# A change to a kernel

A Trainium2 kernel in raw Bass. Each change is traced through the code before it is run; then its result is given, and at the end why.

## The inputs

From the reference program:

~~~python
D_MODEL = 1024
BATCH = 1
SEQ = 256
DEPTH = 1
MEM_LEN = 256
RMS_EPS = 1e-6
SB_HEADS = 16
SB_HEAD_DIM = 64
SB_WIDTH = SB_HEADS * SB_HEAD_DIM
SB_BLOCK = 128
SSM_EXPAND = 2
SSM_INNER = SSM_EXPAND * D_MODEL
SSM_HEAD_DIM = 64
SSM_HEADS = SSM_INNER // SSM_HEAD_DIM
SSM_GROUPS = 4
SSM_STATE = 128
SSM_CONV = 4
SSM_CHUNK = 128
SSM_CONV_DIM = SSM_INNER + 2 * SSM_GROUPS * SSM_STATE
XA_HEADS = 4
XA_HEAD_DIM = D_MODEL // XA_HEADS
FFN_HIDDEN = ((8 * D_MODEL + 767) // 768) * 256
IN_SIZES = (SB_WIDTH, SB_WIDTH, SB_WIDTH, SSM_INNER, SSM_CONV_DIM, SSM_HEADS, D_MODEL, D_MODEL)
IN_WIDTH = 3 * SB_WIDTH + SSM_INNER + SSM_CONV_DIM + SSM_HEADS + 2 * D_MODEL
DEPTH_2 = 2
N_MIXERS = 3
HEAD_DIM = 64
N_MIX_HEADS = 12
MIX_WIDTH = N_MIX_HEADS * HEAD_DIM
N_MEM_HEADS = 4
MEM_WIDTH = N_MEM_HEADS * HEAD_DIM
OUT_WIDTH = MIX_WIDTH + MEM_WIDTH
Q_BLOCK = 128
MLA_Q_RANK = 256
MLA_KV_RANK = 128
MLA_NOPE_DIM = 64
MLA_ROPE_DIM = 32
MLA_V_DIM = 64
ROPE_THETA = 10000.0
def setup_inputs(seed=0):
    out = dict(first_inputs(seed))
    for name, value in second_inputs(seed + 1).items():
        if name != "x":
            out[name + "_2"] = value
    return out
def setup_inputs(seed=0):
    import zlib
    import numpy as np
    out = dict(_drawn_inputs(seed))
    spreads = {}
    factors = {'conv_b': 5.692,
     'g_ssm_norm': 3.977,
     'g_post_mix': 3.158,
     'g_pre_xa': 4.147,
     'g_mem': 2.731,
     'g_post_xa': 3.94,
     'g_pre_ffn': 3.745,
     'g_post_ffn': 5.345,
     'norm_mix_2': 3.481,
     'mem_norm_2': 8.0,
     'mem_q_gain_2': 8.0,
     'mem_k_gain_2': 8.0,
     'fox_q_gain_2': 8.0,
     'fox_k_gain_2': 8.0,
     'mla_qa_norm_2': 8.0,
     'mla_kva_norm_2': 5.242,
     'mla_q_gain_2': 8.0,
     'mla_k_gain_2': 8.0,
     'ffn_conv_b_2': 8.0}
    for name, (base, spread) in spreads.items():
        noise = np.random.default_rng([zlib.crc32(name.encode()), seed]).standard_normal(out[name].shape)
        drawn = base * np.exp(spread * noise) if base else spread * noise
        out[name] = jnp.asarray(drawn.astype(out[name].dtype))
    for name, factor in factors.items():
        out[name] = (out[name] * factor).astype(out[name].dtype)
    return out
~~~

## The kernel

This version passes the check below. Parts that the changes do not touch are left out, as marked.

~~~python
from contextlib import ExitStack
import math
import concourse.bass as bass
from concourse import mybir
F32 = mybir.dt.float32
F32R = mybir.dt.float32r
I32 = mybir.dt.int32
ALU = mybir.AluOpType
ACT = mybir.ActivationFunctionType
AX = mybir.AxisListType.X
P = 128
SEQ = 256
MT = SEQ // P
# ... lines 14 to 18 left out
NEG = -1.0e30
SB_HEADS, SB_DIM = 16, 64
STICK = SB_HEADS // 2
SSM_INNER, SSM_HEADS, SSM_HD, SSM_GROUPS, SSM_STATE = 2048, 32, 64, 4, 128
XBC = SSM_INNER + 2 * SSM_GROUPS * SSM_STATE
GH = SSM_HEADS // SSM_GROUPS
# ... lines 25 to 36 left out
MEM_W = MEM_HEADS * HD
# ... lines 38 to 42 left out
Q_RANK, KV_RANK, ROPE = 256, 128, 32
QK = HD + ROPE
# ... lines 45 to 70 left out
    def at(self, *key):
        assert key not in self.counts, (self.name, key)
        self.n += 1
        self.counts[key] = self.n * self.unit
        return self.sem, self.unit
    def by(self, *key):
        return self.sem, self.unit if self.known is None else self.known[key]
class Kernel:
# ... lines 79 to 84 left out
    def memory(self):
        nc = self.nc
        self.top = -(-nc.sbuf_base // 64) * 64
# ... lines 88 to 90 left out
        self.X_both = self.sb("x", [P, 2, KD, SEQ], F32R)
        self.X = [self.X_both[:, part, :, :] for part in range(2)]
        x_lo_at = self.top - 4 * KD * SEQ
        y_hi_at = self.top
        self.Y = [self.sb(n, [P, 2 * KD, SEQ], F32R) for n in ("y_hi", "y_lo")]
        y_lo_at = self.top - 8 * KD * SEQ
        self.res = self.sb("res", [P, MT, D])
        self.ident, self.ones, self.upto, self.beyond, self.neg_from, self.neg_ones, self.strict, self.causal = (
            self.sb(name, [P, P]) for name in ("ident", "ones", "upto", "beyond", "neg_from", "neg_ones", "strict", "causal"))
        self.half_neg = self.sb("half_neg", [P, 64])
        self.cols = self.sb("cols", [P, 5 * P])
        self.small = self.sb("small", [P, 16])
        self.diag_at = self.top
        self.diag = self.sb("diag", [P, 2, MT, P])
        self.squares = self.sb("squares", [P, 16])
        self.parts = self.sb("norm_parts", [P, 20])
        self.head_cols = self.sb("head_cols", [P, 16])
        self.bcast = self.sb("bcast", [P, 4, 32])
# ... lines 109 to 111 left out
        self.memory_kv_at = self.top
        self.memory_kv = self.sb("memory_kv", [P, MT, 2 * MEM_W])
        self.memory_rstd = self.sb("memory_rstd", [P, MT, MEM_HEADS])
        self.psum_a, self.psum_b, self.psum_c = (
            self.ctx.enter_context(nc.psum_tensor(n, [P, w], F32)) for n, w in (("psum_a", 1024), ("psum_b", 1024), ("psum_c", 2048)))
        self.stage = self.put("stage", [P, 5, P], y_hi_at)
# ... lines 118 to 124 stand in the diff
        self.b_n = self.put("b_n", [P, 2, P], y_hi_at + 14336)
        self.normed_rows = self.put("normed_rows", [P, MT, D], y_hi_at + half)
        self.junk_rows = self.put("junk_rows", [P, MT, D], y_lo_at + half)
        at = self.top = -(-self.top // 128) * 128
# ... lines 129 to 135 left out
        self.dts = self.put("dts", [P, 5, MT, SSM_HEADS], at + 32768)
        self.conv = self.put("conv", [P, 2, 4, SEQ], at + 34048)
        self.cb = self.put("cb", [P, 2, MT, P], self.diag_at)
        self.late = self.put("late", [P, 2, GW], self.memory_kv_at)
# ... lines 140 to 166 left out
        self.cum_rows = self.put("fox_cum_rows", [P, SEQ], at + 37440, F32R)
# ... lines 168 to 187 left out
        self.lat_rope_t = self.put("mla_rope_t", [P, 2, 2, SEQ], at + 31232)
        self.q_raw = self.put("mla_queries_raw", [P, MT, 4 * ROPE], at + 35328)
        self.lat_prob = self.put("mla_prob", [P, 2, 2, 512], x_hi_at)
        self.lat_prob_t = self.put("mla_prob_t", [P, 2, 512], x_lo_at)
        self.lat_sq_rows = self.put("mla_squares", [P, MT, 4 * QK + SEQ], y_hi_at + half + 3072)
        self.rotated = self.put("mla_rotated", [P, MT, 4, 64], y_lo_at + half + 3072)
        self.lat_rows = self.put("mla_latent_rows", [P, MT, Q_RANK + KV_RANK], y_lo_at + half + 5120)
        self.top = at + 42240
    def sb(self, name, shape, dt=F32):
        tensor = self.nc.alloc_sbuf_tensor_at(name, shape, dt, offset=self.top)
        self.top += -(-4 * math.prod(shape[1:]) // 32) * 32
        return tensor
    def put(self, name, shape, offset, dt=F32):
        return self.nc.alloc_sbuf_tensor_at(name, shape, dt, offset=offset)
    def weights(self):
# ... lines 203 to 284 left out
        self.before = {name: UNITS[j - 2] for j, (name, _) in enumerate(UNITS) if j >= 2}
        del self.before["fmq"], self.before["fvf"]
        self.col_of, at = {}, 0
# ... lines 288 to 292 left out
    def semaphores(self, known):
        def new(name, unit=1):
            s = Signal(self.nc, self.ctx, name, known, unit)
            self.signals.append(s)
            return s
# ... lines 298 to 301 left out
        self.rounded, self.split, self.used = new("rounded"), new("split"), new("used")
        self.arrived_first = new("arrived_first", 16)
        self.rounded_part, self.split_part = new("rounded_part"), new("split_part")
        self.masks, self.cols_turned, self.cols_in, self.scaled_gains = (new(n) for n in ("masks", "cols_turned", "cols_in", "scaled_gains"))
        self.out_act, self.out_dve = new("out_act"), new("out_dve")
        (self.norm_sq_act, self.norm_sq_dve, self.norm_mean, self.norm_root, self.scaled_act, self.scaled_dve, self.turned, self.hi_made,
         self.lo_made) = (new(n) for n in ("norm_sq_act", "norm_sq_dve", "norm_mean", "norm_root", "norm_scaled_act", "norm_scaled_dve", "turned",
                                           "hi_made", "lo_made"))
        self.part_made, self.norm_part, self.post_part = new("part_made"), new("norm_part"), new("post_part")
        self.res_added, self.post_sq_act, self.post_gain_dve, self.post_sums, self.post_mean, self.post_root = (
            new(n) for n in ("res_added", "post_sq_act", "post_gain_dve", "post_sums", "post_mean", "post_root"))
        (self.stick_z, self.stick_min, self.stick_exp, self.stick_ln, self.stick_max, self.stick_logs, self.stick_s, self.stick_wt,
         self.stick_wm, self.stick_o, self.stick_hi, self.stick_lo) = (new("stick_" + n) for n in (
             "z", "min", "exp", "ln", "max", "logs", "s", "wt", "wm", "o", "hi", "lo"))
        self.dt_act, self.dt_dve, self.conv_act, self.conv_dve, self.conv_silu, self.xs_turned, self.xs_act, self.xs_dve = (
# ... lines 317 to 326 stand in the diff
        self.gate_made = new("gate_made")
        self.merge_made, self.merge_hi, self.merge_lo = (new("merge_" + n) for n in ("made", "hi", "lo"))
        self.rot_step, self.rot_made = new("rot_step"), new("rot_made")
        self.qk_in_v, self.rope_step_pool = new("sm_qk_in_v"), new("hd_rope_pool")
        (self.qk_turned, self.qk_in, self.scored, self.masked, self.peaked, self.peak_in, self.exped, self.inverse, self.normed,
         self.p_turned, self.p_in, self.weighed, self.o_hi, self.o_lo) = (new("sm_" + n) for n in (
# ... lines 333 to 360 left out
def sync_program(k):
# ... lines 362 to 364 left out
    for p, (key, parts) in enumerate(k.pieces):
# ... lines 366 to 368 left out
        if p == 0:
            _, nk, n, src = parts[0]
            dst = k.raw[:, s, 0:nk * n].rearrange("p (k n) -> p k n", n=n)
            sp.dma_start(dst[:, 0:2, :], src[:, 0:2, :]).then_inc(*k.arrived_first.at())
            sp.dma_start(dst[:, 2:4, :], src[:, 2:4, :]).then_inc(*k.arrived[s].at(*key, 0))
            continue
        for off, nk, n, src in parts:
            dst = k.raw[:, s, 0:nk * n].rearrange("p (k n) -> p k n", n=n)[:, :, off:off + src.shape[2]]
            sp.dma_start(dst, src).then_inc(*k.arrived[s].at(*key, off))
# ... lines 378 to 387 left out
def dve_split(k, n=2):
    dve = k.nc.vector
    for p in range(k.dve_split_at, min(k.dve_split_at + n, len(k.pieces))):
# ... lines 391 to 393 left out
        dve.tensor_tensor(k.w_lo[:, s, 0:size], k.raw[:, s, 0:size], k.w_hi[:, s, 0:size].bitcast(F32),
                          ALU.subtract).then_inc(*k.split.at(*key))
# ... lines 396 to 400 left out
    at = slice(n * j // of, n * (j + 1) // of)
# ... lines 402 to 411 left out
def act_split_quarter(k, h):
    act, first = k.nc.scalar, k.act_split_at == 0
    key, s, at = quarter_of(k, k.act_split_at, h)
# ... lines 415 to 420 left out
def dve_split_quarter(k, h, in_one=False):
    dve = k.nc.vector
    key, s, at = quarter_of(k, k.dve_split_at, h)
    dve.wait_ge(*(k.rounded.by(*key) if in_one else k.rounded_part.by(*key, h)))
    dve.tensor_tensor(k.w_lo[:, s, at], k.raw[:, s, at], k.w_hi[:, s, at].bitcast(F32), ALU.subtract).then_inc(
# ... lines 426 to 437 left out
    before, engines = k.before.get(unit, ("", ""))
# ... lines 439 to 458 left out
    for half, j in enumerate(pieces):
# ... lines 460 to 471 left out
def pe_natural_half(k, ps, key, act_in, n, half, after=None):
# ... lines 473 to 484 left out
    for half in range(2):
        pe_natural_half(k, k.bank[unit], (unit, half), act_in, n, half, after)
def act_copy_out(k, unit, dst, scale=1.0):
# ... lines 488 to 490 left out
def dve_copy_out(k, unit, dst, scale=1.0):
# ... lines 492 to 494 left out
def act_norm(k, tag, src, which=0):
    at = 8 + 4 * which
    k.nc.scalar.activation(k.junk_rows[:, 0, :], src[:, 0, :], ACT.Square, accum_out=k.squares[:, at:at + 1]).then_inc(*k.norm_sq_act.at(tag))
def dve_norm_sums(k, tag, src, which=0):
    dve, at = k.nc.vector, 8 + 4 * which
# ... lines 500 to 506 left out
    pool, at = k.nc.gpsimd, 8 + 4 * which
    pool.wait_ge(*k.norm_mean.by(tag))
    pool.tensor_tensor(k.squares[:, at + 2:at + 4], k.squares[:, at:at + 2], k.half_neg[:, 0:2], ALU.pow).then_inc(*k.norm_root.at(tag))
def dve_norm_scale(k, tag, src, which=0):
    dve, at = k.nc.vector, 8 + 4 * which
    dve.wait_ge(*k.norm_root.by(tag))
    dve.tensor_scalar(k.normed_rows[:, 1, :], src[:, 1, :], k.squares[:, at + 3:at + 4], None, ALU.mult).then_inc(*k.scaled_dve.at(tag))
def act_norm_scale(k, tag, src, which=0):
    act, at = k.nc.scalar, 8 + 4 * which
# ... lines 516 to 531 left out
def pe_turn_by(k, tag, src, diagonal, kd):
    pe = k.nc.tensor
    for j in range(kd):
        ps = quarter(k, j)
        for m in range(MT):
            mm = pe.matmul(ps[:, m * P:(m + 1) * P], src[:, m, j * P:(j + 1) * P], diagonal[:, m, :], start=m == 0, stop=True,
                           skip_group_check=True)
        mm.then_inc(*k.turned.at(tag, j))
def act_turn(k, tag, dst, gain, kd=KD, k_to=0, quarters=False, split_after=None):
    act = k.nc.scalar
    for j in range(kd):
        act.wait_ge(*k.turned.by(tag, j))
        act.activation(dst[0][:, k_to + j, :], quarter(k, j), ACT.Copy,
                       scale=k.cols[:, gain + j:gain + j + 1]).then_inc(*k.hi_made.at(tag, j))
# ... lines 546 to 581 left out
def dve_first_norm(k):
    dve, x = k.nc.vector, k.parts
    def squares(m):
        rows = k.res[:, m, part(1)]
# ... lines 586 to 632 left out
        mm = pe.transpose(quarter(k, j)[:, m * P:(m + 1) * P], k.normed_rows[:, m, j * P:(j + 1) * P], k.ident[:])
# ... lines 634 to 657 left out
def dve_post_parts(k, tag, og, gain):
    dve, x = k.nc.vector, k.parts
    def rows(m, c):
# ... lines 661 to 695 left out
def dve_cross_post(k, halves):
    dve, x = k.nc.vector, k.parts
    def rows(m, c):
# ... lines 699 to 790 left out
        for at in range(0, P, ROPE):
# ... lines 792 to 815 left out
        mm = pe.transpose(ps[:, j * P:j * P + n], k.stage[0:n, j, :], k.ident[0:n, 0:n])
    mm.then_inc(*k.cols_turned.at(tag))
def dve_columns(k, tag, parts, ps):
    dve = k.nc.vector
    first, last = parts[0][0] * P, parts[-1][0] * P + parts[-1][1]
# ... lines 821 to 835 left out
        mm = pe.matmul(z[:, b, SEQ:384], k.k_t[r, j, P:SEQ], k.q_t[r, j, P:SEQ], start=False, stop=False, skip_group_check=True)
# ... lines 837 to 844 left out
        mm = pe.matmul(z[:, b, SEQ:384], k.neg_from[:], L[:, SEQ:384], start=False, stop=True, skip_group_check=True)
# ... lines 846 to 872 left out
def dve_stick_softplus(k, j):
    dve, z, L = k.nc.vector, stick_z(k, j), k.stick_l[:, j % 2, :, :]
    strict = k.strict[:].unsqueeze(1).unsqueeze(1).to_broadcast([P, 2, 2, P])
# ... lines 876 to 881 left out
def dve_stick_weights(k, j):
    dve = k.nc.vector
    strict = k.strict[:].unsqueeze(1).to_broadcast([P, 2, P])
# ... lines 885 to 973 left out
        for half in range(2):
# ... lines 975 to 1013 left out
def pe_dt(k):
    pe, ps = k.nc.tensor, k.bank["dt"]
    for half in range(2):
        pe.wait_ge(*k.split.by("dt", half))
        hi, lo = piece_of(k, ("dt", half), 4, SSM_HEADS)
# ... lines 1019 to 1024 left out
def pe_dt_turn(k):
    pe = k.nc.tensor
    pe.wait_ge(*k.dt_dve.by("rows"))
    for m in range(MT):
        mm = pe.transpose(dt_turn_bank(k)[:, SSM_HEADS * m:SSM_HEADS * (m + 1)], dt_rows(k)[:, m * P:(m + 1) * P],
                          k.ident[0:SSM_HEADS, 0:SSM_HEADS])
    mm.then_inc(*k.dt_turned.at())
def act_dt(k):
    act = k.nc.scalar
    tmp, a = k.dts[:, 2, :, :], k.bcast[:, 1, :]
    act.preload_act_table_set("natural_log_exp_and_others")
    act.activation(a, a, ACT.Exp).then_inc(*k.dt_act.at("a"))
    act.wait_ge(*k.dt_dve.by("min"))
    act.activation(tmp, tmp, ACT.Exp).then_inc(*k.dt_act.at("exp"))
    act.wait_ge(*k.dt_act.by("exp"))
    act.activation(tmp, tmp, ACT.Ln, bias=1.0).then_inc(*k.dt_act.at("ln"))
def dve_dt_sums(k):
    dve, ps = k.nc.vector, k.bank["dt"]
    dve.wait_ge(*k.used.by("dt", 1))
    dve.tensor_reduce(dt_rows(k), ps[0:SSM_HEADS, 0:512].rearrange("p (n t) -> p t n", n=2), AX, ALU.add).then_inc(*k.dt_dve.at("rows"))
def dve_dt(k):
    dve = k.nc.vector
    dt, adt, tmp = (k.dts[:, j, :, :] for j in range(3))
    dve.wait_ge(*k.dt_turned.by())
    for m in range(MT):
        t = dve.tensor_tensor(dt[:, m, :], dt_turn_bank(k)[:, SSM_HEADS * m:SSM_HEADS * (m + 1)], k.bcast[:, 0, :], ALU.add)
    t.then_inc(*k.out_dve.at("dt"))
    dve.wait_ge(*k.out_dve.by("dt"))
    dve.tensor_scalar(tmp, dt, 30.0, None, ALU.min).then_inc(*k.dt_dve.at("min"))
    dve.wait_ge(*k.dt_act.by("ln"))
    dve.tensor_tensor(dt, dt, tmp, ALU.max).then_inc(*k.dt_dve.at("dt"))
    dve.wait_ge(*k.dt_dve.by("dt"))
# ... lines 1057 to 1062 stand in the diff
def act_conv_first(k, unit, u, tile):
    act, ps = k.nc.scalar, k.bank[unit]
    act.wait_ge(*k.used.by(unit, 1))
    for j in range(4):
        t = act.activation(k.conv[:, u, j, :], ps[:, j * SEQ:(j + 1) * SEQ], ACT.Identity,
                           scale=conv_col(k, "conv_w", 3, tile + j), bias=conv_col(k, "conv_b", 0, tile + j))
# ... lines 1069 to 1072 left out
    for half in range(2):
# ... lines 1074 to 1077 left out
    for half in range(2):
# ... lines 1079 to 1089 left out
def pe_turn_back(k, c):
# ... lines 1091 to 1095 left out
    for j in range(4):
        for m in range(MT):
            at = 1024 * u + 512 * m + j * P
            mm = pe.transpose(k.psum_c[:, at:at + P], k.conv[:, u, j, m * P:(m + 1) * P], k.ident[:])
    mm.then_inc(*k.xs_turned.at(c))
def act_turn_back(k, c):
    act, u = k.nc.scalar, c % 2
    act.wait_ge(*k.xs_turned.by(c))
    act.activation(k.y_n[:, 0, c * GW:(c + 1) * GW], k.psum_c[:, 1024 * u:1024 * u + 512], ACT.Copy).then_inc(*k.xs_act.at(c))
def dve_turn_back(k, c):
# ... lines 1106 to 1122 stand in the diff
    act.activation(k.dts[:, 4, 0, :], k.dts[:, 4, 0, :], ACT.Exp).then_inc(*k.cum_exp.at("to_end"))
    act.activation(k.dts[:, 3, :, :], k.dts[:, 3, :, :], ACT.Exp).then_inc(*k.cum_exp.at("eac"))
def ssd_cb():
    return slice(512, 512 + 2 * P)
def ssd_x(k, g):
    return k.y_n[:, :, g * GW:(g + 1) * GW].rearrange("p c (h d) -> p c h d", d=SSM_HD)
def ssd_products(k):
    pe = k.nc.tensor
    for g in range(SSM_GROUPS):
# ... lines 1132 to 1135 left out
        for half in range(2):
# ... lines 1137 to 1148 left out
    for c in range(2):
        unit = f"gs{c}"
        if c == 0:
            pe.wait_ge(*k.ssd_state_in.by(3))
# ... lines 1153 to 1156 left out
        for half in range(2):
# ... lines 1158 to 1167 left out
def pe_ssd_scores(k, g):
    pe = k.nc.tensor
    if g:
        pe.wait_ge(*k.ssd_late.by(g - 1))
        pe.wait_ge(*k.ssd_state_in.by(g - 1))
# ... lines 1173 to 1175 left out
    cb = k.psum_b[:, ssd_cb()]
    for c in range(MT):
        mm = pe.matmul(cb[:, P * c:P * c + P], k.b_t[:, g, P * c:P * c + P], k.c_t[:, g, P * c:P * c + P], start=c == 0, stop=True,
                       skip_group_check=True)
    mm.then_inc(*k.ssd_cb.at(g))
    pe.transpose(k.psum_b[:, 0:P], k.b_t[:, g, 0:P], k.ident[:]).then_inc(*k.ssd_bt.at(g))
def pe_ssd_state(k, g):
    pe = k.nc.tensor
    pe.wait_ge(*k.ssd_bn.by(g))
    pe.wait_ge(*k.ssd_xd.by(g))
    pe.matmul(k.psum_b[:, 0:GW], k.b_n[:, g % 2, :], k.xd[:, :, :].rearrange("p h d -> p (h d)"), start=True,
              stop=True).then_inc(*k.ssd_state.at(g))
def pe_ssd_off(k, g):
    pe = k.nc.tensor
    pe.wait_ge(*k.ssd_state_in.by(g))
    pe.wait_ge(*k.ssd_cbm.by(g))
    pe.matmul(k.psum_b[:, 512:512 + GW], k.c_t[:, g, P:SEQ], k.state[:, :], start=True, stop=True).then_inc(*k.ssd_off.at(g))
def act_ssd_bn(k, g):
    act = k.nc.scalar
    act.wait_ge(*k.ssd_bt.by(g))
    act.activation(k.b_n[:, g % 2, :], k.psum_b[:, 0:P], ACT.Copy).then_inc(*k.ssd_bn.at(g))
def act_ssd_state(k, g):
    act = k.nc.scalar
    act.wait_ge(*k.ssd_state.by(g))
    if g:
        act.wait_ge(*k.ssd_off.by(g - 1))
    act.activation(k.state[:, :], k.psum_b[:, 0:GW], ACT.Copy).then_inc(*k.ssd_state_in.at(g))
def dve_ssd_inputs(k, g):
    dve, u = k.nc.vector, g % 2
    dt = k.dts[:, 0, :, :]
    heads = slice(g * GH, g * GH + GH)
    if g >= 2:
        dve.wait_ge(*k.ssd_own.by(g - 2, 1, 1))
    dve.tensor_tensor(k.xc[:, u, :, :, :], ssd_x(k, g), dt[:, :, heads].unsqueeze(3).to_broadcast([P, MT, GH, SSM_HD]),
                      ALU.mult).then_inc(*k.ssd_xc.at(g))
def dve_ssd_ends(k, g):
    dve, u = k.nc.vector, g % 2
    to_end, heads = k.dts[:, 4, 0, :], slice(g * GH, g * GH + GH)
    dve.wait_ge(*k.cum_exp.by("to_end"))
    dve.wait_ge(*k.ssd_xc.by(g))
    if g:
        dve.wait_ge(*k.ssd_state.by(g - 1))
    dve.tensor_tensor(k.xd[:, :, :], k.xc[:, u, 0, :, :], to_end[:, heads].unsqueeze(2).to_broadcast([P, GH, SSM_HD]),
                      ALU.mult).then_inc(*k.ssd_xd.at(g))
def dve_ssd_scores(k, g):
    dve, u = k.nc.vector, g % 2
    dve.wait_ge(*k.ssd_cb.by(g))
    dve.tensor_tensor(k.cb[:, u, :, :], k.psum_b[:, ssd_cb()].rearrange("p (c t) -> p c t", c=MT),
                      k.upto[:].unsqueeze(1).to_broadcast([P, MT, P]), ALU.mult).then_inc(*k.ssd_cbm.at(g))
def dve_ssd_skip(k, g):
    heads = slice(g * GH, g * GH + GH)
    skip = k.bcast[:, 2, heads].unsqueeze(1).unsqueeze(3).to_broadcast([P, MT, GH, SSM_HD])
    k.nc.vector.tensor_tensor(ssd_x(k, g), ssd_x(k, g), skip, ALU.mult).then_inc(*k.ssd_skip.at(g))
def dve_ssd_late(k, g):
    dve, u = k.nc.vector, g % 2
    eac = k.dts[:, 3, :, :]
    dve.wait_ge(*k.ssd_off.by(g))
    dve.wait_ge(*k.cum_exp.by("eac"))
    dve.tensor_tensor(k.late[:, u, :].rearrange("p (h d) -> p h d", d=SSM_HD),
                      k.psum_b[:, 512:512 + GW].rearrange("p (h d) -> p h d", d=SSM_HD),
                      eac[:, 1, g * GH:g * GH + GH].unsqueeze(2).to_broadcast([P, GH, SSM_HD]), ALU.mult).then_inc(*k.ssd_late.at(g))
    dve.wait_ge(*k.ssd_late.by(g))
# ... lines 1238 to 1274 stand in the diff
    pe.wait_ge(*k.ssd_xc.by(g))
    if g >= 1:
# ... lines 1277 to 1283 stand in the diff
    (g, c, q), dve = ssd_steps()[n], k.nc.vector
    if q:
        x_c = k.y_n[:, c, g * GW:(g + 1) * GW]
        dve.wait_ge(*k.ssd_own.by(g, c, q))
        dve.wait_ge(*k.ssd_kept.by(g))
        dve.tensor_tensor(x_c, k.psum_c[:, 512 * c:512 * c + 512], x_c, ALU.add).then_inc(*k.ssd_y.at(g, c))
# ... lines 1290 to 1354 left out
def dve_ssd(k):
# ... lines 1356 to 1375 left out
    for n in range(16):
# ... lines 1377 to 1395 left out
        if g and s == 2:
            dve_z_norm(k, g - 1)
        if n in (3, 4, 7, 8, 12, 15):
# ... lines 1399 to 1411 stand in the diff
    act.wait_ge(*k.used.by(unit, 1))
    if g >= 2:
        act.wait_ge(*k.z_sq.by(g - 2, 1))
    for m in range(MT):
        act.activation(k.gated[:, u, m, :], k.bank[unit][:, 512 * m:512 * m + 512], ACT.Tanh, scale=0.5).then_inc(*k.z_tanh.at(g, m))
# ... lines 1417 to 1447 left out
def pool_z(k, g):
    pool, u = k.nc.gpsimd, g % 2
    pool.wait_ge(*k.z_mean.by(g))
    pool.tensor_tensor(k.small[:, 8 * u + 2:8 * u + 4], k.small[:, 8 * u:8 * u + 2], k.half_neg[:, 0:2], ALU.pow).then_inc(*k.z_root.at(g))
# ... lines 1452 to 1462 left out
    at = k.col_of["g_ssm_norm"] + g * 4 + j
    return [y[:, g * 4 + j, :] for y in k.Y], k.psum_c[:, 1024 * (g % 2) + j * SEQ:1024 * (g % 2) + (j + 1) * SEQ], k.cols[:, at:at + 1]
def act_z_turn(k, g):
    act = k.nc.scalar
    act.wait_ge(*k.z_turned.by(g))
    for j in range(4):
        (hi, _), src, gain = z_part(k, g, j)
        act.activation(hi, src, ACT.Copy, scale=gain).then_inc(*k.z_hi.at(g, j))
def dve_z_turn(k, g):
    dve = k.nc.vector
    for bank in range(2):
        dve.wait_ge(*k.z_hi.by(g, 2 * bank + 1))
        for j in (2 * bank, 2 * bank + 1):
            (hi, lo), src, gain = z_part(k, g, j)
            dve.scalar_tensor_tensor(out=lo, in0=src, scalar=gain, in1=hi.bitcast(F32), op0=ALU.mult,
                                     op1=ALU.subtract).then_inc(*k.z_lo.at(g, j))
# ... lines 1479 to 1491 left out
def dve_ssm_merge(k, c):
# ... lines 1493 to 1495 left out
    for j in range(2):
# ... lines 1497 to 1503 left out
        dve.tensor_tensor(k.X[1][:, tiles, :], g, k.X[0][:, tiles, :].bitcast(F32), ALU.subtract).then_inc(*k.merge_lo.at(c, j))
# ... lines 1505 to 1510 left out
def dve_rotary(k):
# ... lines 1512 to 1523 left out
    for dst, turn in ((k.rotary[:, 1, :, :], 0.0), (k.rotary[:, 0, :, :], 0.25)):
# ... lines 1525 to 1527 left out
        src = ang
        for part in two_pi:
# ... lines 1530 to 1532 left out
            src = red
# ... lines 1534 to 1546 left out
def dve_peaks(k, i, b, peak, causal):
    dve, sc = k.nc.vector, score_of(k, b)
    dve.wait_ge(*k.scored.by(i, b))
    if causal:
        d = sc[:, 0:384].rearrange("p (b t) -> p b t", t=P)[:, 0:3:2, :]
        dve.tensor_tensor(d, d, k.causal[:].unsqueeze(1).to_broadcast([P, 2, P]), ALU.add).then_inc(*k.masked.at(i, b))
        dve.wait_ge(*k.masked.by(i, b))
    for m, (lo, hi) in enumerate(row_parts(causal)):
# ... lines 1555 to 1561 left out
    for m, (lo, hi) in enumerate(row_parts(causal)):
        act.activation(prob[:, b, lo:hi], sc[:, lo:hi], ACT.Exp, bias=peak[:, b, m:m + 1],
                       accum_out=total[:, b, m:m + 1]).then_inc(*k.exped.at(i, b, m))
def dve_normalize(k, i, b, prob, total, causal):
# ... lines 1566 to 1569 left out
    for m, (lo, hi) in enumerate(row_parts(causal)):
        dve.tensor_scalar(prob[:, b, lo:hi], prob[:, b, lo:hi], total[:, b, m:m + 1], None, ALU.mult).then_inc(*k.normed.at(i, b, m))
# ... lines 1572 to 1574 left out
    for j, at in enumerate([0, P, SEQ] if causal else [0, SEQ, P, SEQ + P]):
        mm = pe.transpose(ps[:, j * P:(j + 1) * P], prob[:, b, at:at + P], k.ident[:])
# ... lines 1577 to 1679 left out
        (hi, _), o = cross_out(k, i, b)
# ... lines 1681 to 1698 left out
        (hi, lo), o = cross_out(k, i, b)
# ... lines 1700 to 1703 left out
def pe_gate_up_first(k, ps, w, after):
    pe = k.nc.tensor
    pe.wait_ge(*k.hi_made.by(after, 0))
    for j in range(2):
        hi, lo = (x[:, 0, j * P:(j + 1) * P] for x in w)
# ... lines 1709 to 1711 left out
    for j in range(2):
        pe.matmul(ps[:, 512 * j + SEQ:512 * j + 512], w[0][:, 0, j * P:(j + 1) * P], k.X[1][:, 0, :], start=False, stop=False,
                  skip_group_check=True)
    pe_turn_late(k, after, 0)
def pe_gate_up(k, tag, h, after=None):
# ... lines 1717 to 1723 left out
    for kt in range(1 if after else 0, KD):
        if after:
            pe.wait_ge(*k.lo_made.by(after, kt))
        hi, lo = ([x[:, kt, j * P:(j + 1) * P] for j in range(2)] for x in w)
# ... lines 1728 to 1756 left out
        mm = three(k, k.psum_c[:, D * m + 512 * n:D * m + 512 * n + 512], [x[:, u, m * P:(m + 1) * P] for x in k.hid],
                   [x[:, 512 * n:512 * n + 512] for x in w], False, True)
# ... lines 1759 to 1763 left out
    ps, at = ((b, 0), (b, 512), (c, 0), (c, D), (c, 512), (c, D + 512))[j % 6]
# ... lines 1765 to 1831 left out
    at = k.col_of[name] + (layer * 6 + tap * 2 + j if name == "ffn_conv_w_2" else layer * 2 + j) * FT + h
# ... lines 1833 to 1950 left out
        mm = three(k, (k.psum_a, k.psum_b)[c][:, 512 * m:512 * m + 512], [y[:, kt, m * P:(m + 1) * P] for y in k.Y],
                   [x[:, kt, :] for x in piece_of(k, key, 4, 512)], False, True)
# ... lines 1953 to 1964 left out
    for at in (0, 32, 64, 96):
# ... lines 1966 to 2019 left out
    _, n, at = fox_rows(k, unit)
# ... lines 2021 to 2029 left out
    dst, n, at = fox_rows(k, unit)
# ... lines 2031 to 2046 left out
def act_fox_gate(k):
    act, tmp = k.nc.scalar, k.gate[:, 1, :, :]
# ... lines 2049 to 2051 left out
    act.activation(tmp, tmp, ACT.Ln, bias=1.0).then_inc(*k.fox_gate_act.at("ln"))
def dve_fox_gate(k):
    dve = k.nc.vector
    logf, tmp = (k.gate[:, j, :, :] for j in range(2))
# ... lines 2056 to 2063 left out
def dve_fox_logs(k):
    dve = k.nc.vector
    logf, tmp = (k.gate[:, j, :, :] for j in range(2))
# ... lines 2067 to 2082 left out
    for at in (0, 64):
# ... lines 2084 to 2088 left out
    for at in (32, 96):
# ... lines 2090 to 2092 left out
class FoxPair:
    def __init__(self, k, n):
# ... lines 2095 to 2097 left out
        self.before = ("fox", n - 1)
# ... lines 2099 to 2104 left out
        else:
# ... lines 2106 to 2109 left out
            src, at = (k.fv, P * i) if i < 4 else (k.ft, P * (i - 4))
# ... lines 2111 to 2127 left out
    for j, rows in enumerate((x.q, x.kk)[:1 if x.memory else 2]):
# ... lines 2129 to 2142 left out
def pe_fox_scores(k, n):
# ... lines 2144 to 2148 left out
    for m, (lo, hi) in enumerate(x.parts):
        for b in range(2):
            r = slice(64 * b, 64 * b + 64)
            mm = pe.matmul(x.score[b][:, lo:hi], x.queries[r, P * m:P * m + P], x.keys[r, 0:hi - lo], start=m == 0, stop=x.memory,
                           skip_group_check=True)
# ... lines 2154 to 2157 left out
    for lo, hi in x.parts:
# ... lines 2159 to 2162 left out
    for b in range(2):
        pe.matmul(diagonal_of(x.score[b]), k.ident_r[:], k.causal_r[:].unsqueeze(1).to_broadcast([P, 2, P]), start=False, stop=True,
                  skip_group_check=True).then_inc(*k.scored.at(x.key, b))
# ... lines 2166 to 2169 left out
        for m, (lo, hi) in enumerate(x.parts):
# ... lines 2171 to 2177 left out
        for m, (lo, hi) in enumerate(x.parts):
# ... lines 2179 to 2187 left out
        for m, (lo, hi) in enumerate(x.parts):
# ... lines 2189 to 2193 left out
        for j, at in enumerate([0, SEQ, P, SEQ + P] if x.memory else [0, P, SEQ]):
# ... lines 2195 to 2238 left out
        for half in range(2):
# ... lines 2240 to 2244 left out
def natural_tiles(k, ps, key, act_in, n, k0, nk, first, count, rounds=False, after=None, part_of=None, quarters=False, by_rows=False):
# ... lines 2246 to 2500 left out
    for j, (at, n) in enumerate(((0, Q_RANK), (Q_RANK, KV_RANK))):
# ... lines 2502 to 2505 left out
    at = Q_RANK + KV_RANK
# ... lines 2507 to 2525 left out
    for j, (at, n) in enumerate(((0, Q_RANK), (Q_RANK, KV_RANK))):
# ... lines 2527 to 2531 left out
    for j, (at, n) in enumerate(((0, Q_RANK), (Q_RANK, KV_RANK))):
# ... lines 2533 to 2554 left out
def rotate(k, engine, step, key, x, heads):
    x1, x2 = x[:, :, :, 0:16], x[:, :, :, 16:32]
    c, s = (k.rotary[:, j, :, :].unsqueeze(2).to_broadcast([P, MT, heads, 16]) for j in range(2))
    tmp = [k.rotated[:, :, j, 0:heads * 16].rearrange("p m (h d) -> p m h d", h=heads) for j in range(4)]
# ... lines 2559 to 2563 left out
def dve_rope_keys(k):
# ... lines 2565 to 2571 left out
    tmp = rotate(k, dve, k.rope_step, "k", k.k_r[:, :, :].unsqueeze(2), 1)
# ... lines 2573 to 2576 left out
def pool_rope_queries(k, g):
# ... lines 2578 to 2580 left out
    tmp = rotate(k, pool, k.rope_step_pool, q, k.q_raw[:, :, :].rearrange("p m (h d) -> p m h d", d=ROPE), 4)
    for m in range(MT):
        for x, y, at, op in ((tmp[0], tmp[1], 0, ALU.subtract), (tmp[2], tmp[3], 16, ALU.add)):
# ... lines 2584 to 2586 left out
def act_up_queries(k, g):
# ... lines 2588 to 2594 left out
    heads = ps.rearrange("p m (h d) -> p m h d", d=QK)
# ... lines 2596 to 2653 left out
def act_lat_memory(k):
    act, ps = k.nc.scalar, k.psum_b
    act.wait_ge(*k.used.by("mla1", 0))
    rows = ps[:, :].rearrange("p (m n) -> p m n", m=MT)[:, :, 0:MEM_W]
# ... lines 2658 to 2673 left out
        self.before = ("mla", n - 1)
# ... lines 2675 to 2701 left out
    before = ("mla", 2 * g + 1)
# ... lines 2703 to 2705 left out
    for j, rows in enumerate((k.q_rope, k.k_rope)):
# ... lines 2707 to 2732 left out
    for j, rows in enumerate((x.q, x.kk)[:1 if x.memory else 2]):
# ... lines 2734 to 2744 left out
def pe_lat_scores(k, n):
# ... lines 2746 to 2752 left out
    for m, (lo, hi) in enumerate(x.parts):
        for b in range(2):
            r = slice(64 * b, 64 * b + 64)
            mm = pe.matmul(x.score[b][:, lo:hi], x.queries[r, P * m:P * m + P], x.keys[r, 0:hi - lo], start=m == 0, stop=x.memory,
                           skip_group_check=True)
# ... lines 2758 to 2761 left out
    for m, (lo, hi) in enumerate(x.parts):
        for b in range(2):
            r = slice(64 * b + 32 * x.j, 64 * b + 32 * x.j + 32)
            pe.matmul(x.score[b][:, lo:hi], x.rope[0][r, P * m:P * m + P], x.rope[1][r, 0:hi - lo], start=False, stop=False,
                      skip_group_check=True)
    for b in range(2):
        pe.matmul(diagonal_of(x.score[b]), k.ident_r[:], k.causal_r[:].unsqueeze(1).to_broadcast([P, 2, P]), start=False, stop=True,
                  skip_group_check=True).then_inc(*k.scored.at(x.key, b))
# ... lines 2770 to 2774 left out
        for m, (lo, hi) in enumerate(x.parts):
# ... lines 2776 to 2787 left out
        for m, (lo, hi) in enumerate(x.parts):
# ... lines 2789 to 2792 left out
    for half in range(2):
# ... lines 2794 to 2819 left out
def lat_out(k, c, half, by_rows=False):
# ... lines 2821 to 3039 left out
def tensor_program(k):
    pe, A, B = k.nc.tensor, k.psum_a, k.psum_b
    pe.wait_ge(*k.first_rows.by("g_pre_mix", 0))
    pe.wait_ge(*k.masks.by("ident"))
    pe_columns(k, "first", [(0, 8)], B)
    pe.wait_ge(*k.cols_in.by("first"))
# ... lines 3046 to 3063 left out
    pe.wait_ge(*k.masks.by("freq", 15))
# ... lines 3065 to 3069 left out
    first = turned_tiles(k, "bc0", k.X, 0)
    take(first, 1)
    pe_dt_turn(k)
    take(first, 3)
    take(turned_tiles(k, "bc0", k.X, 1), 4)
    pe_bank(k, "bc1")
    pe_turned(k, "bc1", k.X)
    pe_cum(k)
    for c in range(4):
        pe_bank(k, f"xs{c}")
# ... lines 3080 to 3085 stand in the diff
    for c in range(2):
        pe_ssm(k, c)
    for half in range(2):
        pe.wait_ge(*k.merge_lo.by(half, 1))
# ... lines 3090 to 3096 left out
        pe_turned(k, unit, k.Y, after="mem" if unit == "kx0" else None, late=unit == "kx0")
    pe_turn(k, "xa", range(4))
    pe_bank(k, "vx0")
    for half in range(2):
# ... lines 3101 to 3131 left out
def scalar_program(k):
# ... lines 3133 to 3139 left out
    act.wait_ge(*k.cols_in.by("first"))
    act_turn(k, "mix", k.X, col["g_pre_mix"], quarters=True)
    for name, dst, scale in (("q", k.q_t, SB_DIM ** -0.5), ("k", k.k_t, 1.0)):
# ... lines 3143 to 3156 left out
    act_split(k)
    act.preload_act_table_set("silu_and_others")
    for u, dst in ((0, k.b_t), (1, k.c_t)):
        act_conv_first(k, f"bc{u}", u, 16 + 4 * u)
# ... lines 3161 to 3166 stand in the diff
        act_conv_first(k, f"xs{c}", c % 2, 4 * c)
        act_split(k)
        act_conv_silu(k, f"xs{c}", c % 2, k.conv[:, c % 2, :, :])
        if c:
# ... lines 3171 to 3250 left out
def vector_program(k):
# ... lines 3252 to 3254 left out
    dve.wait_ge(*k.cols_in.by("first"))
    dve_turn(k, "mix", k.X, col["g_pre_mix"], quarters=True)
    for name, dst, scale in (("q", k.q_t, SB_DIM ** -0.5), ("k", k.k_t, 1.0)):
# ... lines 3258 to 3265 left out
    dve.wait_ge(*k.masks.by("freq", 15))
# ... lines 3267 to 3279 left out
    dve_split(k, 1)
    dve.wait_ge(*k.dt_act.by("a"))
    dve_dt(k)
    dve_split(k)
# ... lines 3284 to 3289 stand in the diff
            dve_split(k)
        if c in (1, 2):
            dve_turn_back(k, c - 1)
    dve_ssd(k)
# ... lines 3294 to 3413 left out
~~~

## The check

Each version is built for the chip and then run in the instruction-level simulator with its race detector on. The run must end, and the outputs must be finite and agree with the reference within bounds. A version can fail by a data race, a semaphore race, a deadlock, NaN or inf, wrong values, a read of memory that it has not written, or a refusal by the build. The simulator fills memory that was never written with NaN and refuses most reads of bytes that still belong to an earlier tile.

## Change 1, to the kernel above

~~~diff
--- before.py
+++ after.py
@@ -118,7 +118,10 @@
         half = 4 * KD * SEQ
         self.stick_l = self.put("stick_l", [P, 2, 2, 384], y_hi_at + half)
         self.stick_w = self.put("stick_w", [P, 2, 2, 384], y_lo_at + half)
-        self.rows = self.put("rows", [P, 2, 4, 4, P], y_lo_at)
+        self.rows = self.put("rows", [P, 4, 4, P], y_lo_at)
+        self.sums_t = self.put("sums_t", [P, 4, SSM_GROUPS, P], y_lo_at + half, F32R)
+        self.sums_s = self.put("sums_s", [P, SSM_GROUPS, P], y_hi_at + 10240, F32R)
+        self.cum_t = [self.put(n, [P, SEQ], o, F32R) for n, o in (("cum_t_hi", y_hi_at + 15360), ("cum_t_lo", self.memory_kv_at + 2048))]
         self.xc = self.put("xc", [P, 2, MT, GH, SSM_HD], y_hi_at)
         self.xd = self.put("xd", [P, GH, SSM_HD], y_hi_at + 8192)
         self.state = self.put("state", [P, GW], y_hi_at + 12288)
@@ -317,10 +320,11 @@
             new(n) for n in ("dt_act", "dt_dve", "conv_act", "conv_dve", "conv_silu", "xs_turned", "xs_act", "xs_dve"))
         self.dt_turned = new("dt_turned")
         self.cum_made, self.cum_exp = new("cum_made"), new("cum_exp")
-        (self.ssd_rows, self.ssd_cb, self.ssd_bt, self.ssd_bn, self.ssd_xc, self.ssd_xd, self.ssd_cbm, self.ssd_state, self.ssd_state_in,
+        self.cum_act, self.cum_dve, self.sums_made, self.sums_in = new("cum_act"), new("cum_dve"), new("sums_made"), new("sums_in", 16)
+        (self.ssd_cb, self.ssd_bt, self.ssd_bn, self.ssd_xc, self.ssd_xd, self.ssd_cbm, self.ssd_state, self.ssd_state_in,
          self.ssd_off, self.ssd_skip, self.ssd_late, self.ssd_kept, self.ssd_seg, self.ssd_exp, self.ssd_decay, self.ssd_own,
          self.ssd_y) = (new("ssd_" + n) for n in (
-             "rows", "cb", "bt", "bn", "xc", "xd", "cbm", "state", "state_in", "off", "skip", "late", "kept", "seg", "exp", "decay",
+             "cb", "bt", "bn", "xc", "xd", "cbm", "state", "state_in", "off", "skip", "late", "kept", "seg", "exp", "decay",
              "own", "y"))
         self.z_tanh, self.z_read, self.z_gated, self.z_sq, self.z_mean, self.z_root, self.z_norm, self.z_turned, self.z_hi, self.z_lo = (
             new("z_" + n) for n in ("tanh", "read", "gated", "sq", "mean", "root", "norm", "turned", "hi", "lo"))
@@ -1057,6 +1061,11 @@
     for m in range(MT):
         dve.scalar_tensor_tensor(out=adt[:, m, :], in0=dt[:, m, :], scalar=-1.0, in1=k.bcast[:, 1, :], op0=ALU.mult,
                                  op1=ALU.mult).then_inc(*k.dt_dve.at("adt", m))
+    for m in range(MT):
+        by_step = tmp[:, m, :].rearrange("p (q h g) -> p g q h", q=2, h=4)
+        dve.scalar_tensor_tensor(out=by_step, in0=dt[:, m, :].rearrange("p (g q h) -> p g q h", g=SSM_GROUPS, q=2), scalar=-1.0,
+                                 in1=k.bcast[:, 1, :].rearrange("p (g q h) -> p g q h", g=SSM_GROUPS, q=2), op0=ALU.mult,
+                                 op1=ALU.mult).then_inc(*k.dt_dve.at("adt_turned", m))
 def conv_col(k, name, tap, j):
     at = k.col_of[name] + tap * (XBC // P) + j
     return k.cols[:, at:at + 1]
@@ -1106,17 +1115,31 @@
     dve, u = k.nc.vector, c % 2
     dve.wait_ge(*k.xs_turned.by(c))
     dve.tensor_copy(k.y_n[:, 1, c * GW:(c + 1) * GW], k.psum_c[:, 1024 * u + 512:1024 * u + 1024]).then_inc(*k.xs_dve.at(c))
+def cum_rows(k):
+    return k.psum_c[0:SSM_HEADS, P:P + SEQ]
 def pe_cum(k):
     pe, adt = k.nc.tensor, k.dts[:, 1, :, :]
-    pe.wait_ge(*k.dt_dve.by("adt", 1))
+    pe.wait_ge(*k.dt_dve.by("adt_turned", 1))
     for c in range(MT):
         pe.matmul(k.psum_c[:, 32 * c:32 * c + 32], k.upto[:], adt[:, c, :], start=c == 0, stop=True, skip_group_check=True)
+    for c in range(MT):
+        pe.matmul(cum_rows(k)[:, P * c:P * c + P], k.dts[:, 2, c, :], k.upto[:], start=False, stop=True, skip_group_check=True)
     pe.matmul(k.psum_c[:, 64:96], k.beyond[:], adt[:, 0, :], start=False, stop=True, skip_group_check=True).then_inc(*k.cum_made.at())
 def act_cum(k):
     act = k.nc.scalar
     act.wait_ge(*k.cum_made.by())
     act.activation(k.dts[:, 3, :, :], k.psum_c[:, 0:64].rearrange("p (c h) -> p c h", c=MT), ACT.Copy)
     act.activation(k.dts[:, 4, 0, :], k.psum_c[:, 64:96], ACT.Copy).then_inc(*k.cum_exp.at("copied"))
+def act_cum_rows(k):
+    act = k.nc.scalar
+    act.activation(k.cum_t[0][0:SSM_HEADS, :], cum_rows(k), ACT.Copy).then_inc(*k.cum_act.at("hi"))
+    act.wait_ge(*k.used.by("att1", 1))
+    act.activation(k.sums_s[:, :, :], k.neg_ones[:].unsqueeze(1).to_broadcast([P, SSM_GROUPS, P]), ACT.Copy).then_inc(*k.cum_act.at("ones"))
+def dve_cum_rows(k):
+    dve = k.nc.vector
+    dve.wait_ge(*k.cum_act.by("hi"))
+    dve.tensor_tensor(k.cum_t[1][0:SSM_HEADS, :], cum_rows(k), k.cum_t[0][0:SSM_HEADS, :].bitcast(F32),
+                      ALU.subtract).then_inc(*k.cum_dve.at("lo"))
 def act_cum_exp(k):
     act = k.nc.scalar
     act.wait_ge(*k.cum_exp.by("copied"))
@@ -1238,37 +1261,53 @@
     dve.wait_ge(*k.ssd_skip.by(g))
     x_1 = k.y_n[:, 1, g * GW:(g + 1) * GW]
     dve.tensor_tensor(x_1, x_1, k.late[:, u, :], ALU.add).then_inc(*k.ssd_kept.at(g))
-def pool_ssd_rows(k, g):
-    pool, u, adt = k.nc.gpsimd, g % 2, k.dts[:, 1, :, :]
-    if g >= 2:
-        pool.wait_ge(*k.ssd_own.by(g - 2, 1, 1))
-    for c in range(MT):
-        for q in range(2):
-            heads = adt[:, c, g * GH + 4 * q:g * GH + 4 * q + 4].unsqueeze(2).to_broadcast([P, 4, P])
-            pool.tensor_tensor(k.rows[:, u, 2 * c + q, :, :], k.upto[:].unsqueeze(1).to_broadcast([P, 4, P]), heads,
-                               ALU.mult).then_inc(*k.ssd_rows.at(g, c, q))
+def step_rows(n, at=0, count=10):
+    return slice(32 * (n % 4) + at, 32 * (n % 4) + at + count)
+def pool_ssd_heads(k):
+    pool = k.nc.gpsimd
+    pool.wait_ge(*k.masks.by("ident"))
+    for n in range(4):
+        r, at = step_rows(n, 0, 8), 32 * n
+        first, second = (k.ident[r, at + 4 * j:at + 4 * j + 4].unsqueeze(2).to_broadcast([8, 4, SSM_GROUPS * P]) for j in range(2))
+        pool.tensor_tensor(k.sums_t[r, :, :, :].rearrange("p h g t -> p h (g t)"), first, second, ALU.add).then_inc(*k.sums_made.at("t", n))
+def pool_ssd_sums(k):
+    pool = k.nc.gpsimd
+    pool.wait_ge(*k.cum_act.by("ones"))
+    pool.wait_ge(*k.cum_dve.by("lo"))
+    for n in range(4):
+        c, q = n // 2, n % 2
+        for j in range(2):
+            src = k.cum_t[j][16 * q:16 * q + 16, P * c:P * c + P]
+            pool.dma_start(k.sums_t[step_rows(n, 8 + j, 1), :, :, :].rearrange("p h g t -> p (h g) t"), src).then_inc(*k.sums_in.at("t", n, j))
+            pool.dma_start(k.sums_s[step_rows(n, 4 * j, 4), :, :], src).then_inc(*k.sums_in.at("s", n, j))
 def ssd_seg(k, q):
     return k.psum_c[:, 1024 + 512 * q:1536 + 512 * q]
 def ssd_steps():
     return [(g, c, q) for g in range(SSM_GROUPS) for c in range(MT) for q in range(2)]
 def pe_ssd_decay(k, n):
     (g, c, q), pe = ssd_steps()[n], k.nc.tensor
-    pe.wait_ge(*k.ssd_rows.by(g, c, q))
+    if n == 0:
+        pe.wait_ge(*k.sums_in.by("s", 3, 1))
+        pe.wait_ge(*k.sums_made.by("t", 3))
     if n >= 2:
         pe.wait_ge(*k.ssd_exp.by(*ssd_steps()[n - 2]))
-    pe.matmul(ssd_seg(k, q), k.beyond[:], k.rows[:, g % 2, 2 * c + q, :, :].rearrange("p h t -> p (h t)"), start=True,
+    r = step_rows(n)
+    pe.matmul(ssd_seg(k, q).rearrange("p (h t) -> p h t", h=4), k.sums_s[r, g, :], k.sums_t[r, :, g, :], start=True,
               stop=True).then_inc(*k.ssd_seg.at(g, c, q))
 def act_ssd_decay(k, n):
     (g, c, q), act = ssd_steps()[n], k.nc.scalar
     act.wait_ge(*k.ssd_seg.by(g, c, q))
-    act.activation(k.rows[:, g % 2, 2 * c + q, :, :], ssd_seg(k, q).rearrange("p (h t) -> p h t", h=4),
-                   ACT.Exp).then_inc(*k.ssd_exp.at(g, c, q))
+    if g:
+        act.wait_ge(*k.ssd_own.by(g - 1, c, q))
+    act.activation(k.rows[:, n % 4, :, :], ssd_seg(k, q).rearrange("p (h t) -> p h t", h=4),
+                   ACT.Exp, scale=-1.0).then_inc(*k.ssd_exp.at(g, c, q))
 def dve_ssd_decay(k, n):
     (g, c, q), dve = ssd_steps()[n], k.nc.vector
-    r = k.rows[:, g % 2, 2 * c + q, :, :]
+    r = k.rows[:, n % 4, :, :]
     dve.wait_ge(*k.ssd_exp.by(g, c, q))
     dve.wait_ge(*k.ssd_cbm.by(g))
-    dve.tensor_tensor(r, r, k.cb[:, g % 2, c, :].unsqueeze(1).to_broadcast([P, 4, P]), ALU.mult).then_inc(*k.ssd_decay.at(g, c, q))
+    dve.scalar_tensor_tensor(out=r, in0=r, scalar=3.0e38, in1=k.cb[:, g % 2, c, :].unsqueeze(1).to_broadcast([P, 4, P]), op0=ALU.min,
+                             op1=ALU.mult).then_inc(*k.ssd_decay.at(g, c, q))
 def pe_ssd_own(k, n):
     (g, c, q), pe = ssd_steps()[n], k.nc.tensor
     pe.wait_ge(*k.ssd_decay.by(g, c, q))
@@ -1277,7 +1316,7 @@
         pe.wait_ge(*k.ssd_y.by(g - 1, c))
     for h in range(4):
         at = 512 * c + (4 * q + h) * SSM_HD
-        mm = pe.matmul(k.psum_c[:, at:at + SSM_HD], k.rows[:, g % 2, 2 * c + q, h, :], k.xc[:, g % 2, c, 4 * q + h, :],
+        mm = pe.matmul(k.psum_c[:, at:at + SSM_HD], k.rows[:, n % 4, h, :], k.xc[:, g % 2, c, 4 * q + h, :],
                        start=q == 0 and h == 0, stop=True, skip_group_check=True)
     mm.then_inc(*k.ssd_own.at(g, c, q))
 def dve_ssd_own(k, n):
@@ -1399,13 +1438,9 @@
             dve_split(k, 1)
 def gpsimd_ssd(k):
     k.nc.gpsimd.wait_ge(*k.used.by("att1", 1))
-    k.nc.gpsimd.wait_ge(*k.dt_dve.by("adt", 1))
-    pool_ssd_rows(k, 0)
-    pool_ssd_rows(k, 1)
-    pool_ssd_rows(k, 2)
-    pool_z(k, 0)
-    pool_ssd_rows(k, 3)
-    for g in (1, 2, 3):
+    pool_ssd_heads(k)
+    pool_ssd_sums(k)
+    for g in range(SSM_GROUPS):
         pool_z(k, g)
 def act_z_tanh(k, g):
     unit, act, u = f"z{g}", k.nc.scalar, g % 2
@@ -3080,6 +3115,7 @@
         pe_turned(k, f"xs{c}", k.X)
         if c == 1:
             pe.wait_ge(*k.cum_exp.by("copied"))
+            pe.wait_ge(*k.cum_dve.by("lo"))
         if c:
             pe_turn_back(k, c - 1)
     pe_ssd(k)
@@ -3161,6 +3197,7 @@
         act_split(k)
         act_conv_silu(k, f"bc{u}", u, dst)
     act_cum(k)
+    act_cum_rows(k)
     for c in range(4):
         if c >= 2:
             act.wait_ge(*k.xs_turned.by(c - 2))
@@ -3284,6 +3321,7 @@
     for u in range(2):
         dve_conv(k, f"bc{u}", u, 16 + 4 * u)
         dve_split(k)
+    dve_cum_rows(k)
     for c in range(4):
         dve_conv(k, f"xs{c}", c % 2, 4 * c)
         if c < 3:
~~~

### Trace

1. Hunks in order.
- Memory: `rows` shrinks to [P,4,4,P]. New `sums_t`, `sums_s` and `cum_t` (hi, lo), all F32R.
- Semaphores: `ssd_rows` goes; `cum_act`, `cum_dve`, `sums_made` and `sums_in` (unit 16) come.
- `dve_dt`: a second product into `tmp` = `dts[:,2]`, heads permuted.
- `pe_cum`: two more matmuls into `psum_c[0:32,128:384]`; new `act_cum_rows`, `dve_cum_rows`.
- `pool_ssd_rows` is replaced by `pool_ssd_heads` and `pool_ssd_sums` (16 DMAs).
- `pe_ssd_decay` becomes a K=10 matmul; `act_ssd_decay` gets `scale=-1.0` and an own-wait; `dve_ssd_decay` gets a min.
- `pe_ssd_own` reads slot `n % 4`; the gpsimd order changes; calls and one wait are added in three engine programs.

2. Bytes. Y is 16384 per half, `half` = 8192. In y_lo: `rows` 0..8192, `sums_t` 8192..16384. In y_hi: `xc` 0..8192, `xd` 8192..10240, `sums_s` 10240..12288, `state` 12288..14336, `b_n` 14336..15360, `cum_t_hi` 15360..16384. These tile without overlap. `cum_t_lo` is `memory_kv_at` + 2048..3072, and `late` is 4096 bytes there, so it lies under `late[:,1]`. Step 9 returns to that.

3. Does the permutation hold? `"p (q h g) -> p g q h"` puts head g*8+4q+h in column 16q+4h+g. Head 13 (g=1,q=1,h=1) goes to column 21. Overwriting `tmp` follows `dve.wait_ge(*k.dt_dve.by("dt"))`, after the max that read it; ACT's Ln was awaited earlier. `adt_turned` comes after `adt` on the same in-order engine and semaphore, so PE's new wait covers `adt` too. The operands have three free dimensions.

4. PSUM in `pe_cum`. The c=0 matmul with `start` clears bank 0 on all four quadrants, as the Trainium skill's PSUM page states. Columns 32..64, then 128..256 and 256..384 on partitions 0..31, then 64..96 all find clear bits and overwrite. Row r of `cum_rows` is the sum over s of tmp[s,r]*upto[s,t], an inclusive running sum. All 384 columns stay in one 512-column bank.

5. Can readers of bank 0 collide? ACT reads it in `act_cum` and then for `hi`; DVE waits `cum_act.by("hi")`, and ACT reads nothing more of it in the printed code before PE reuses it. PE's `pe_turn_back(0)` rewrites bank 0 only after `cum_exp` "copied" and `cum_dve` "lo". "lo" follows "hi" by DVE's wait, so both readers are done.

6. `act_cum_rows`: `cum_t_hi` is written before the att1 wait. Its bytes are the tail of `normed_rows` row 1; the PE transposes of that signalled `turned`, which ACT awaited in `act_turn`. `stick_l` ends at 14336 and does not reach it. `sums_s` does cover stick bytes and is written after `used.by("att1",1)`. The `neg_ones` writer's place is left out; its name gives -1, and its sign is needed below.
Could the att1 wait hang ACT? The printed PE text after bc1 has no att unit; its exact place is in lines left out. Old Pool code needed att1 before any decay. No cycle is shown.
DVE's wait on "hi" sits after `dve_conv` for bc1, and `pe_cum` follows `pe_turned` for bc1. PE needs from DVE only `adt_turned`, already issued.

7. Heads: n=1 has r = 32..40 and `ident[32:40, 32:36]`, `[32:40, 36:40]`. Row 32+i gets 1 at h = i%4, over all 512 (g,t). n=3 uses start 96. Starts are 0, 32, 64, 96. Pool touches SBUF only. The write to `sums_t` follows att1, so the stick and Y readers are past.

8. DMAs. n=3: c=1, q=1; src is `cum_t[j][16:32, 128:256]`, 16 rows ordered 4h+g. Destination `sums_t` row 104+j is one partition of (h g) t: 16×128, matching order. Destination `sums_s` rows 96+4j..+4 has partition h, free g: row 4h+g matches. Source and destination shapes differ, [16,128] against [1,16,128] and [4,4,128], at equal counts of 2048. Whether the builder takes that is not printed. Each side steps partitions in dim 0 only, which the Trainium skill's DMA page requires. That page also says a float32r destination always casts and casts belong to GpSimd; these are issued on `pool`.
ACT's fill with -1 precedes the row overwrites through `cum_act.by("ones")`; `lo` is awaited. Rows 8 and 9 of `sums_s` keep -1.

9. Sixteen increments of 16 give 256. `sums_in.by("s",3,1)` is the last one issued, value 256, so no partial mixture of DMAs can satisfy it. All source reads are then complete. `late[:,1]` is first written at g=1 behind `ssd_off.by(1)`, a PE signal. The PE order is in omitted lines, but group 0's decays likely come before group 1's `ssd_off`. That closes the overlap as far as the print shows.

10. Value for a decay step n: rows 0-3 contribute hi of cum[s,h], rows 4-7 lo, rows 8 and 9 minus hi and lo of cum[t,h]. The result is cum_s - cum_t; `scale=-1.0` gives exp(cum_t - cum_s). Partition s, free (h,t), as in the old product with `beyond`. Hi plus lo preserves accuracy. Rows read are 32(n%4)..+10, all written: 0..8 by Pool in `sums_t` plus two DMA rows; 8 DMA rows plus two of -1 in `sums_s`.

11. Above the diagonal (s>t) the exponent is positive and may pass 88, giving inf in `rows`. Then `op0=ALU.min` with 3.0e38 makes it finite, and `cb`, multiplied by `upto`, is 0 there, so the product is 0. No NaN forms. An intermediate inf may still exist in SBUF; whether the simulator objects to it is not known, and the size depends on dt values not printed.

12. Slots. n=0..3 fill slots 0..3; n=4 (g=1,c=0,q=0) reuses slot 0 after `ssd_own.by(0,0,0)`; n=15 reuses slot 3 after own(2,1,1). Each is exactly n-4. For g=0, ACT has already awaited att1 for the y_lo bytes. PSUM: n writes bank 2+q of `psum_c` after `ssd_exp` of n-2. Row tiles of neighbouring steps differ, and the skill warns about different row tiles in one bank; neighbours use different banks, and same-bank steps are separated by that wait. Owns write banks 0 and 1.

13. Removed: Pool's wait on own(g-2), replaced by ACT's. Pool's `pool_z` 0..3 now follow the DMA issue, which depends on nothing in z. The later Y writes of `act_z_turn` follow `z_turned` from PE, and need psum_c banks that the decays use, so they come after the sums are read.

14. No ordering or value fault was found. The riskiest access is the PE read of the DMA-built `sums_s`/`sums_t`, closed by `pe.wait_ge(*k.sums_in.by("s", 3, 1))` at 256. Remaining doubts, in order: inf before the min, then the unequal DMA shapes at build. The forecast is a pass.

Verdict before the run: it passes the check (chance of passing: 71 in 100).

### Result

The version produced NaN or inf.

~~~text
NonfiniteError: dt.float32@psum_c_set+1024:[[2048, 128], [1, 512]]_acted has 1853 nonfinite elements, 2.82745361328125%
~~~

## Trying a fix

Step 11 found it: above the diagonal `act_ssd_decay` takes Exp of a large positive exponent. The message's `psum_c`+1024 by 512 is `ssd_seg` for q=0; 1853 of 65536 elements is 2.83 percent. The minimum in `dve_ssd_decay` comes too late. The exponent needs a bound before Exp.

~~~diff
--- before.py
+++ after.py
@@ -1301,5 +1301,7 @@
         act.wait_ge(*k.ssd_own.by(g - 1, c, q))
     act.activation(k.rows[:, n % 4, :, :], ssd_seg(k, q).rearrange("p (h t) -> p h t", h=4),
-                   ACT.Exp, scale=-1.0).then_inc(*k.ssd_exp.at(g, c, q))
+                   ACT.Relu).then_inc(*k.ssd_exp.at(g, c, q, "floor"))
+    act.wait_ge(*k.ssd_exp.by(g, c, q, "floor"))
+    act.activation(k.rows[:, n % 4, :, :], k.rows[:, n % 4, :, :], ACT.Exp, scale=-1.0).then_inc(*k.ssd_exp.at(g, c, q))
 def dve_ssd_decay(k, n):
     (g, c, q), dve = ssd_steps()[n], k.nc.vector
~~~

Relu makes cum_s - cum_t nonnegative, so Exp with scale -1.0 gives at most 1, and `cb` is 0 wherever a true value was cut. Kept entries have s<=t and are already nonnegative. Both instructions run on ACT in order, after the slot's own-wait, so no cross-engine cycle appears. Remaining risks are the activation table's acceptance of Relu and a race or accuracy fault that the early stop hid. Chance of passing: 77 in 100.

The patched version passed the check.

The run confirms that a bound before Exp passes the check; the patched version was not run on a chip. The patch cures the overflow, and K=10 stays. It adds a Relu and an ACT wait to each of 16 steps, and PE still waits for Exp, although Relu is now the last read of `ssd_seg`. "already nonnegative" holds in exact arithmetic; a small negative rounding is cut to 0. `ALU.min` has nothing left to bound.

## Why change 1 failed

The deciding rule is the check's, as the message shows: a nonfinite Exp result is refused where it arises.

The original kernel multiplied `k.beyond` by `rows` built from `upto`. For s > t no step is both after s and up to t, so the sum was 0 and Exp gave 1.

On a chip the min would leave 3.0e38, times a `cb` already zeroed by `upto`: 0. By the code's arithmetic only the checker objects; not run.

The trace in hindsight. Step 11 found the right elements and then let them go: "An intermediate inf may still exist in SBUF; whether the simulator objects to it is not known". The forecast then rested on the product after the min alone. The check as stated lists "NaN or inf" among the failures, and the message shows that this covers an Exp result.

The size was called unprinted, yet `scalar=3.0e38` with `ALU.min` is a guard that serves only if Exp overflows. The cumulative difference over up to 127 steps has no bound in the printed code. Step 14 ranked this doubt first and still forecast a pass.

Step 10 is right about the layout, "as in the old product with `beyond`", but it did not compare the values. In exact arithmetic those agree for s ≤ t only. Comparing the two forms for one pair with s > t would have shown what protection the change removed.

The unequal DMA shapes doubted in step 8 did not stop the build, and the patched version keeps them.

Step 13 says that the writes of `act_z_turn` "need psum_c banks that the decays use". That is false for even g: `z_part` then takes columns from 0 to 1023, which are banks 0 and 1, where the owns write. For g = 2 those writes land on `sums_s`, and those of `dve_z_turn` on `sums_t`, so the order comes from `z_turned`, whose PE transposes follow the decays on PE in lines left out, and not from the banks.

To carry over. When a masked segment sum is replaced by a difference of running sums, work out the exponent on the masked side too. A clamp or mask applied after Exp does not keep Exp's own output finite for a checker that inspects it.
